# A change to a kernel

A Trainium2 kernel in Tile for eight cores. Each change is traced through the code before it is run; then its result is given, and at the end why.

## The inputs

From the reference program:

~~~python
D_MODEL = 1024
BATCH = 1
SEQ = 256
DEPTH = 2
ROPE_THETA = 10000.0
NORM_EPS = 1e-6
Q_BLOCK = 128
A_HEADS = 8
A_NOPE = 64
A_ROPE = 32
A_KV_RANK = 128
A_V_DIM = 64
A_SCALE = (A_NOPE + A_ROPE) ** -0.5
IDX_HEADS = 8
IDX_DIM = 64
TOPK_MAX = 256
B_HEADS = 4
B_QK_DIM = 64
B_V_DIM = 2 * B_QK_DIM
C_HEADS = 16
C_GROUPS = 4
C_HPG = C_HEADS // C_GROUPS
C_DIM = 64
CMP_LEN = 32
CMP_STRIDE = 16
CMP_HIDDEN = 128
SEL_BLOCK = 64
SEL_TOPN = 16
WINDOW = 512
C_Q_BLOCK = 16
D_FF = -(-8 * D_MODEL // (3 * 256)) * 256
EVEN_SPLITS = [A_HEADS * A_NOPE, A_HEADS * A_ROPE, A_KV_RANK, A_ROPE, IDX_HEADS * IDX_DIM, IDX_DIM, IDX_HEADS,
               B_HEADS * 2 * B_QK_DIM, B_HEADS * 2 * B_QK_DIM, B_HEADS * B_V_DIM]
EVEN_IN = sum(EVEN_SPLITS)
ODD_SPLITS = [C_HEADS * C_DIM] + [C_GROUPS * C_DIM] * 6 + [C_HEADS * 3]
ODD_IN = sum(ODD_SPLITS)
kernel_name = 'hybrid_dsa_diff_nsa_trunk'
_drawn_inputs = setup_float32
def setup_float32(seed: int = 0) -> dict:
    key = jax.random.key(0)
    k = jax.random.split(key, 19)
    n_even = (DEPTH + 1) // 2
    n_odd = DEPTH // 2
    out_gain = (2 * DEPTH) ** -0.5
    return {
        'x': jax.random.normal(k[0], (BATCH, SEQ, D_MODEL), jnp.float32),
        'norm_mix': _gain(k[1], (DEPTH, D_MODEL)),
        'norm_ffn': _gain(k[2], (DEPTH, D_MODEL)),
        'norm_final': _gain(k[3], (D_MODEL,)),
        'ev_w_in': _w(k[4], (n_even, D_MODEL, EVEN_IN), D_MODEL),
        'ev_kv_gain': _gain(k[5], (n_even, A_KV_RANK)),
        'ev_w_uk': _w(k[6], (n_even, A_HEADS, A_NOPE, A_KV_RANK), A_KV_RANK),
        'ev_w_uv': _w(k[7], (n_even, A_HEADS, A_KV_RANK, A_V_DIM), A_KV_RANK),
        'ev_lambda': 0.1 * jax.random.normal(k[8], (n_even, 4, B_QK_DIM), jnp.float32),
        'ev_subln': _gain(k[9], (n_even, B_V_DIM)),
        'ev_w_out': _w(k[10], (n_even, D_MODEL, D_MODEL), D_MODEL, out_gain),
        'od_w_in': _w(k[11], (n_odd, D_MODEL, ODD_IN), D_MODEL),
        'od_cmp_pe': 0.1 * jax.random.normal(k[12], (n_odd, 2, CMP_LEN, C_DIM), jnp.float32),
        'od_cmp_w1': _w(k[13], (n_odd, 2, CMP_LEN * C_DIM, CMP_HIDDEN), CMP_LEN * C_DIM),
        'od_cmp_w2': _w(k[14], (n_odd, 2, CMP_HIDDEN, C_DIM), CMP_HIDDEN),
        'od_w_out': _w(k[15], (n_odd, D_MODEL, D_MODEL), D_MODEL, out_gain),
        'ffn_w_gate': _w(k[16], (DEPTH, D_MODEL, D_FF), D_MODEL),
        'ffn_w_up': _w(k[17], (DEPTH, D_MODEL, D_FF), D_MODEL),
        'ffn_w_down': _w(k[18], (DEPTH, D_FF, D_MODEL), D_FF, out_gain),
    }
def setup_float32(seed=0):
    import zlib
    import numpy as np
    out = dict(_drawn_inputs(seed))
    spreads = {}
    factors = {'norm_mix': 3.728,
     'norm_ffn': 4.942,
     'norm_final': 9.046,
     'ev_kv_gain': 8.0,
     'ev_subln': 8.0,
     'od_cmp_pe': 14.114}
    for name, (base, spread) in spreads.items():
        noise = np.random.default_rng([zlib.crc32(name.encode()), seed]).standard_normal(out[name].shape)
        drawn = base * np.exp(spread * noise) if base else spread * noise
        out[name] = __import__('jax').numpy.asarray(drawn.astype(out[name].dtype))
    for name, factor in factors.items():
        out[name] = (out[name] * factor).astype(out[name].dtype)
    return out
def setup_inputs():
    return {k: jnp.asarray(v).astype(jnp.bfloat16) for k, v in setup_float32(0).items()}
~~~

## The kernel

This version passes the check below. Parts that the changes do not touch are left out, as marked.

~~~python
import math
from contextlib import ExitStack
import ml_dtypes
import numpy as np
from concourse import bass, mybir
from concourse.masks import make_identity
F32 = mybir.dt.float32
BF = mybir.dt.bfloat16
ALU = mybir.AluOpType
ACTF = mybir.ActivationFunctionType
AX = mybir.AxisListType
G8 = [list(range(8))]
HALF = (0, 1)
# ... lines 14 to 30 left out
def _tables():
# ... lines 32 to 40 left out
    valid = ((np.arange(2)[None, :] * 128 + p[:, None]) >= 31).astype(np.float32)
# ... lines 42 to 51 left out
    cmt = np.zeros((128, 256), np.float32)
    cmt[:15] = np.where(ok, 0.0, NEG)
    cmq = np.zeros((128, 2, 16), np.float32)
# ... lines 55 to 69 left out
def _body(tc, ins, outs):
    nc = tc.nc
    out = outs[0]
    V, S, G, PE, SY = nc.vector, nc.scalar, nc.gpsimd, nc.tensor, nc.sync
# ... lines 74 to 78 left out
    with tc.sbuf_pool(name="sb", bufs=1) as pool, \
# ... lines 80 to 83 left out
        def sb(shape, dt, name, tag=None, bufs=1):
            if tag is None:
                return pool.tile(shape, dt, name=name)
            return pool.tile(shape, dt, name=name, tag=tag, bufs=bufs)
# ... lines 88 to 92 left out
        pm, pt, pa = ps_of(pmm, "mm"), ps_of(ptr, "tr"), ps_of(pacc, "acc")
        def mm(o, l, r, start=True, stop=True):
            PE.matmul(o, l, r, start=start, stop=stop, skip_group_check=True)
# ... lines 96 to 102 left out
        def exchange(dsts, srcs, **how):
            cc, sent = group["cc"], []
            for d, f in zip(dsts, srcs):
                src, sem = f(), next(group["sems"])
                sent.append((sem, cc.remote_dma_broadcast_einops(d, src, remote_sem=sem, **how), d))
            for sem, n, d in sent:
                cc.wait_inc(sem, n, acquire=[d])
        AG = dict(repeat="R p f -> S p R f")
        A2A = dict(rearrange="R p S f -> S p R f")
# ... lines 112 to 117 left out
        got = {n: [sb([128, 8, 128], BF, f"{n}a{t}") for t in HALF] for n in ("x1", "rd0", "x2", "o1", "x3", "rd1", "x4")}
        both = lambda *names: [a[:] for n in names for a in got[n]]
        ppid = PE.partition_id()
        hoff = (ppid % 2) * 128
        spid = S.partition_id()
        S.preload_act_table(ACTF.Exp)
        x_own = sb([64, 1024], BF, "x_own")
        x_tok = sb([128, 2, 1024], BF, "x_tok")
        xr = ins["x"][0].rearrange("(t p) f -> p t f", p=128)
        gl = sb([40, 128], BF, "gl")
        wev = ins["ev_w_in"][0].rearrange("(k p) n -> p k n", p=128)
        wX = sb([128, 8, 584], BF, "wX")
        SY.dma_start(out=x_tok[:, 0, :], in_=xr[:, 0, :])
        S.dma_start(out=x_own[0:32, :], in_=ins["x"][0, bass.ds(spid * 32, 32), :])
        SY.dma_start(out=gl[0:16, :], in_=ins["norm_mix"].rearrange("l (k p) -> (l k) p", p=128))
        SY.dma_start(out=x_tok[:, 1, :], in_=xr[:, 1, :])
        for i in range(2):
            SY.dma_start(out=wX[:, 4 * i:4 * i + 4, :], in_=wev[:, 4 * i:4 * i + 4, 928:1512])
        SY.dma_start(out=gl[16:32, :], in_=ins["norm_ffn"].rearrange("l (k p) -> (l k) p", p=128))
        SY.dma_start(out=gl[32:40, :], in_=ins["norm_final"].rearrange("(k p) -> k p", p=128))
        tab = sb([128, 626], F32, "tab")
        SY.dma_start(out=tab[:], in_=d_static[:, :])
        pid = SY.partition_id()
        hb = pid // 2
        SY.dma_start(out=x_own[32:64, :], in_=ins["x"][0, bass.ds(pid * 32, 32), :])
        pcf = sb([128, 320], F32, "pcf")
        SY.dma_start(out=pcf[:], in_=d_pc[bass.ds(pid, 1), :, :].rearrange("a p f -> p (a f)"))
        pcb = sb([128, 384], BF, "pcb")
        SY.dma_start(out=pcb[:], in_=d_pcb[bass.ds(pid, 1), :, :].rearrange("a p f -> p (a f)"))
        wq = sb([128, 8, 96], BF, "wq")
        SY.dma_start(out=wq[:, :, 0:64], in_=wev[:, :, bass.ds(pid * 64, 64)])
        SY.dma_start(out=wq[:, :, 64:96], in_=wev[:, :, bass.ds(pid * 32 + 512, 32)])
        wK = sb([128, 8, 160], BF, "wK")
        SY.dma_start(out=wK[:], in_=wev[:, :, 768:928])
        wukb = sb([64, 128], BF, "wukb")
        SY.dma_start(out=wukb[:], in_=ins["ev_w_uk"][0, bass.ds(pid, 1)].rearrange("h d c -> (h d) c"))
        kvg = sb([32, 128], BF, "kvg")
        SY.dma_start(out=kvg[:], in_=ins["ev_kv_gain"][0:1, :].to_broadcast([32, 128]))
        wB = sb([128, 8, 384], BF, "wB")
        for i, o in enumerate((1512, 2024, 2536)):
            SY.dma_start(out=wB[:, :, i * 128:(i + 1) * 128], in_=wev[:, :, bass.ds(hb * 128 + o, 128)])
        sbt = sb([128, 672], BF, "sbt")
        SY.dma_start(out=sbt[:], in_=d_sbf[:, :])
        slg = sb([128, 128], BF, "slg")
        SY.dma_start(out=slg[:], in_=ins["ev_subln"][0:1, :].to_broadcast([128, 128]))
        lamb = sb([128, 256], BF, "lamb")
        SY.dma_start(out=lamb[:], in_=ins["ev_lambda"].rearrange("a i d -> a (i d)").to_broadcast([128, 256]))
        wuv = sb([128, 8, 64], BF, "wuv")
        SY.dma_start(out=wuv[:], in_=ins["ev_w_uv"][0].rearrange("h c d -> c h d"))
        xoc = sb([128, 2, 128], BF, "xoc")
        SY.dma_start(out=xoc[:], in_=xr[:, :, bass.ds(pid * 128, 128)])
        def load_ffn(l):
            wgu = sb([128, 8, 704], BF, f"wgu{l}", "wgu")
            wg, wu = wgu[:, :, 0:352], wgu[:, :, 352:704]
            SY.dma_start(out=wg, in_=ins["ffn_w_gate"][l].rearrange("(k p) n -> p k n", p=128))
            SY.dma_start(out=wu, in_=ins["ffn_w_up"][l].rearrange("(k p) n -> p k n", p=128))
            wd = sb([128, 3, 1024], BF, f"wd{l}", "wd")
            def load_down():
                SY.dma_start(out=wd[:, 0:2, :], in_=ins["ffn_w_down"][l, 0:256, :].rearrange("(k p) n -> p k n", p=128))
                SY.dma_start(out=wd[0:96, 2, :], in_=ins["ffn_w_down"][l, 256:352, :])
            return wg, wu, wd, load_down
        idb = sb([128, 128], BF, "idb")
        make_identity(nc, idb[:])
        idf = sb([128, 128], F32, "idf")
        make_identity(nc, idf[:])
        mhalf = sb([128, 4], F32, "mhalf")
        G.memset(mhalf[:], -0.5)
        onesb = sb([128, 1], BF, "onesb")
        G.memset(onesb[:], 1.0)
        biasA = sb([64, 256], BF, "biasA")
        G.memset(biasA[:], 0.0)
        zw = sb([128, 512], BF, "zw")
        V.memset(zw[:], 0.0)
        sendQ = sb([128, 8, 32], F32, "sendQ")
# ... lines 192 to 209 stand in the diff
        esel = tab[:, 384:416]
        iwm = tab[:, 416:432].rearrange("p (r h) -> p r h", r=2)
        valid = tab[:, 432:434]
        esel4 = tab[:, 434:562]
        eselg = tab[:, 562:626].rearrange("p (g q) -> p g q", g=2)
        trib, triT, r4b, cmt = sbt[:, 0:128], sbt[:, 128:256], sbt[0:64, 256:384], sbt[:, 384:640]
        cmq = sbt[:, 640:672].rearrange("p (t n) -> p t n", t=2)
# ... lines 217 to 221 left out
        def warm(n):
            pw = pt([128, 512], "pw")
            for _ in range(n):
                mm(pw[:], zw[:, 0:128], zw[:])
        def rsqrt_col(dst, ss, n, eng=V):
            shp = list(dst.shape)
            tmp = pool.tile([128, shp[1]], F32, name=f"rs{cnt[0]}")
            cnt[0] += 1
            eng.tensor_scalar(tmp[0:shp[0]], ss, 1.0 / n, EPS, ALU.mult, ALU.add)
            G.tensor_tensor(dst, tmp[0:shp[0]], mhalf[0:shp[0], 0:shp[1]], ALU.pow)
# ... lines 232 to 236 left out
        warm(3)
        pgT = pa([128, 40], "pgT", BF)
        PE.transpose(pgT[:, 0:16], gl[0:16, :], idb[0:16, 0:16])
# ... lines 240 to 244 left out
        for t in HALF:
            S.activation(junk[:], x_tok[:, t, :], ACTF.Square, accum_out=ssx[:, t:t + 1])
        xhi = sb([128, 8, 256], BF, "xhi")
        xlo = sb([128, 8, 256], BF, "xlo")
        pxs = [pm([128, 2, 256], "px", BF) for _ in range(4)]
        pxo = pa([128, 8, 32], "pxo", BF)
        def px_half(t):
            for k in range(8):
                PE.transpose(pxs[k % 4][:, k // 4, t * 128:(t + 1) * 128], x_tok[:, t, k * 128:(k + 1) * 128], idb[:])
        px_half(0)
        for k in range(8):
            PE.transpose(pxo[:, k, :], x_own[0:32, k * 128:(k + 1) * 128], idb[0:32, 0:32])
# ... lines 257 to 259 left out
        V.tensor_tensor(xof[:], pxo[:], gT[:, 0:8].unsqueeze(2).to_broadcast([128, 8, 32]), ALU.mult)
        G.tensor_copy(xoh[:, :, 0, :], xof[:])
        G.tensor_tensor(xoh[:, :, 1, :], xof[:], xoh[:, :, 0, :], ALU.subtract)
        xohf = xoh[:].rearrange("p k a q -> p k (a q)")
        for k in range(8):
            px = pxs[k % 4][:, k // 4, :]
            S.activation(xhi[:, k, :], px, ACTF.Copy, scale=gT[:, k:k + 1])
            V.scalar_tensor_tensor(xlo[:, k, :], px, gT[:, k:k + 1], xhi[:, k, :], ALU.mult, ALU.subtract)
        rsqrt_col(rx[:, 0:2], ssx[:, 0:2], 1024.0, G)
        warm(5)
        pIQ = pa([128, 336], "pIQ")
        pIK = [pa([128, 64], "pIK"), pt([128, 64], "pIK")]
        pw = pt([128, 512], "pw")
# ... lines 273 to 290 left out
        rope_parts(v4(uq[:]), v4(vq[:]), v4(pIQ[:, 0:256]), co64.unsqueeze(1).to_broadcast([128, 4, 64]),
                   so64.unsqueeze(1).to_broadcast([128, 4, 64]), 32, V)
        yiw = sb([128, 8], F32, "yiw")
        G.memset(yiw[0:64], 0.0)
# ... lines 295 to 350 left out
        S.activation(rel[:, 1, :], prs[1][:], ACTF.Relu)
        V.tensor_scalar(rel[:, 0, :], prs[0][:], 0.0, None, ALU.max)
        pg2 = pt([128, 40], "pg2", BF)
        PE.transpose(pg2[:], gl[:], idb[0:40, 0:40])
        pKo = pm([64, 160], "pKo")
        for k in range(8):
            mm(pKo[:], xohf[:, k, :], wK[:, k, :], start=(k == 0), stop=(k == 7))
        psc = pa([64, 128], "psc")
        for r in (1, 0):
            for h in HALF:
                mm(psc[h * 32:h * 32 + 32, :], ew[:, r, :], rel[:, r, h * 128:(h + 1) * 128], start=(r == 1), stop=(r == 0))
        yK = sb([64, 160], F32, "yK")
        S.activation(yK[:], pKo[:], ACTF.Copy, scale=rx[0:64, 2:3])
        S.copy(gT[:, 16:40], pg2[:, 16:40])
# ... lines 365 to 367 left out
        V.tensor_tensor(sc[:], psc[:], cown2, ALU.add)
# ... lines 369 to 382 left out
        vBr = sb([128, 3, 128], F32, "vBr")
        def brope(i, c, s, eng):
            u, v, y = (v4(a[:, i], 2) for a in (uB, vBr, yB))
            return [lambda: eng.tensor_tensor(u, y, c, ALU.mult),
                    lambda: eng.tensor_tensor(v[:, :, 0:32], y[:, :, 32:64], s[:, :, 0:32], ALU.mult),
                    lambda: eng.tensor_tensor(v[:, :, 32:64], y[:, :, 0:32], s[:, :, 32:64], ALU.mult),
                    lambda: eng.tensor_tensor(vBr[:, i], vBr[:, i], uB[:, i], ALU.add)]
        pBq = pm([128, 128], "pBq")
        def bq(ks):
            for k in ks:
                mm(pBq[:], xhi[:, k, bass.ds(hoff, 128)], wB[:, k, 0:128], start=(k == 0), stop=False)
                mm(pBq[:], xlo[:, k, bass.ds(hoff, 128)], wB[:, k, 0:128], start=False, stop=(k == 7))
        pk32 = pa([32, 160], "pk32")
        mm(pk32[:], esel[0:64, :], yK[:])
        pqn = pt([64, 256], "pqn")
        for t in range(2):
            PE.transpose(pqn[:, t * 128:(t + 1) * 128], yq[:, t, 0:64], idf[:])
        pqr = pt([32, 256], "pqr")
        for t in range(2):
            PE.transpose(pqr[:, t * 128:(t + 1) * 128], vQ[:, t, :], idf[:])
        bq(range(0, 4))
        yk32 = sb([32, 160], F32, "yk32")
        S.copy(yk32[:], pk32[:])
        ssc = sb([32, 1], F32, "ssc")
        S.activation(junk[0:32, 0:128], yk32[:, 0:128], ACTF.Square, accum_out=ssc[:])
        qTn = sb([64, 256], F32, "qTn")
        S.copy(qTn[:], pqn[:])
        S.copy(sendR[:], pqr[:].rearrange("p (s f) -> p s f", s=8))
# ... lines 411 to 413 left out
        rope_parts(v4(kro[:], 1), v4(krt[:], 1), v4(yk32[:, 128:160], 1), co32[0:32].unsqueeze(1), so32[0:32].unsqueeze(1), 16, G)
        rsqrt_col(rc[:], ssc[:], 128.0, G)
        G.tensor_tensor(kro[:], kro[:], krt[:], ALU.add)
        ckg = sb([32, 128], F32, "ckg")
        topk(range(0, 2), [lambda: None, lambda: None, lambda: V.tensor_tensor(ckg[:], yk32[:, 0:128], kvg[:], ALU.mult)])
        pql = pm([128, 256], "pql")
# ... lines 420 to 422 left out
        S.activation(ckv[:], ckg[:], ACTF.Copy, scale=rc[:])
        S.copy(sendQ[:], pql[:].rearrange("p (s f) -> p s f", s=8))
        pkT = pt([128, 64], "pkT")
        PE.transpose(pkT[:, 0:32], ckv[:], idf[0:32, 0:32])
        PE.transpose(pkT[0:32, 32:64], kro[:], idf[0:32, 0:32])
        S.activation(yB[:, 2, :], pBq[:], ACTF.Copy, scale=rxh[:])
        S.copy(sendK[:], pkT[:, 0:32])
        S.copy(sendL[:], pkT[0:32, 32:64])
        lam_init = 0.8 - 0.6 * math.exp(0.0)
        lp = sb([128, 2, 64], F32, "lp")
        lv = lamb[:].rearrange("p (a b d) -> p a b d", a=2, b=2)
        G.tensor_tensor(lp[:], lv[:, :, 0, :], lv[:, :, 1, :], ALU.mult)
        exchange([recvR[:], recvQ[:]], [lambda: sendR[:], lambda: sendQ[:]], **A2A)
        exchange([recvK[:], recvL[:]], [lambda: sendK[:], lambda: sendL[:]], **AG)
        wo0 = sb([128, 8, 128], BF, "wo0")
        G.memset(wo0[0:1, 0, 0:1], 0.0)
# ... lines 439 to 444 stand in the diff
            S.activation(junk[:, 0:64], lp[:, i, :], ACTF.Copy, accum_out=ls[:, i:i + 1])
        S.activation(le[:], ls[:], ACTF.Exp)
        pBk = [pm([128, 128], "pBk") for _ in range(2)]
        for t in HALF:
            for k in range(8):
                mm(pBk[t][:], xhi[:, k, t * 128:(t + 1) * 128], wB[:, k, 128:256], start=(k == 0), stop=False)
                mm(pBk[t][:], xlo[:, k, t * 128:(t + 1) * 128], wB[:, k, 128:256], start=False, stop=(k == 7))
            S.activation(yB[:, t, :], pBk[t][:], ACTF.Copy, scale=rx[:, t:t + 1])
        topk(range(2, 4))
        topk(range(4, 8), brope(2, ch64.unsqueeze(1).to_broadcast([128, 2, 64]), sh64.unsqueeze(1).to_broadcast([128, 2, 64]), V))
        for f in brope(0, cos64[:, 0:1, :].to_broadcast([128, 2, 64]), sin64[:, 0:1, :].to_broadcast([128, 2, 64]), G):
            f()
        nlam = sb([128, 1], F32, "nlam")
        G.tensor_tensor(nlam[:], le[:, 1:2], le[:, 0:1], ALU.subtract)
        G.tensor_scalar(nlam[:], nlam[:], -lam_init, 0.0, ALU.add, ALU.add)
        slgf = sb([128, 128], F32, "slgf")
        G.tensor_scalar(slgf[:], slg[:], 1.0 - lam_init, 0.0, ALU.mult, ALU.add)
        def fold(w, gcol, eng, ks=range(8)):
            for k in ks:
                if eng is V:
                    V.tensor_scalar(w[:, k, :], w[:, k, :], gT[:, gcol + k:gcol + k + 1], None, ALU.mult)
                else:
                    G.tensor_scalar(w[:, k, :], w[:, k, :], gT[:, gcol + k:gcol + k + 1], 1.0, ALU.mult, ALU.mult)
        fold(ffw0[0], 16, G)
        kr = brope(1, cos64[:, 1:2, :].to_broadcast([128, 2, 64]), sin64[:, 1:2, :].to_broadcast([128, 2, 64]), V)
        mhi = m8[32:64].rearrange("p a b -> p (a b)")
        mrev = bass.AP(tensor=mhi.tensor, offset=mhi.offset + 63, ap=[list(mhi.ap[0]), [-1, 64]])
# ... lines 472 to 477 left out
        V.tensor_reduce(mb[:, 0:1], mb[:], axis=AX.X, op=ALU.min)
        kr[2]()
        for h in HALF:
            V.tensor_scalar(thr[h * 32:h * 32 + 32], mb[:, 0:1], -1.0e29, None, ALU.max)
        kr[3]()
        for h in HALF:
# ... lines 484 to 486 left out
        denA, mxA, nmA, rA = (sb([128, 2], F32, n) for n in ("denA", "mxA", "nmA", "rA"))
        pA = [sb([128, 256], BF, f"pA{r}") for r in range(2)]
        qlT = recvQ[:].rearrange("p h q -> p (h q)")
        qrT = recvR[:].rearrange("p h q -> p (h q)")
        def bv(t):
            ps = pm([128, 128], "pBv")
# ... lines 493 to 504 stand in the diff
            mm(ps[:], qlT[:, r * 128:(r + 1) * 128], recvK[:], start=True, stop=False)
# ... lines 506 to 511 stand in the diff
        ckvT = sb([128, 256], F32, "ckvT")
        S.copy(ckvT[:].rearrange("p (r q) -> p r q", r=8), recvK[:])
        kbT = sb([128, 256], F32, "kbT")
        S.copy(kbT[:], pkb[:])
        for r in range(2):
            mm(sA[r][:], r4b, biasA[:], start=False, stop=True)
        sB = [pm([128, 256], "sB") for _ in range(2)]
        for m in range(2):
            mm(sB[m][:], qbT[m * 64:(m + 1) * 64, :], kbT[m * 64:(m + 1) * 64, :], start=True, stop=False)
            mm(sB[m][:], idb[:], cbh, start=False, stop=True)
        pck = pt([128, 2, 128], "pck")
        for t in range(2):
            PE.transpose(pck[:, t, :], ckvT[:, t * 128:(t + 1) * 128], idf[:])
        denB, mxB, nmB, rB = (sb([128, 2], F32, n) for n in ("denB", "mxB", "nmB", "rB"))
        pB = [sb([128, 256], BF, f"pB{m}") for m in range(2)]
        pps = [pt([128, 2, 128], "ppT", BF) for _ in range(2)]
        pTa = sb([128, 2, 2, 128], BF, "pTa")
        ckvb = sb([128, 2, 128], BF, "ckvb")
        for r in range(2):
            V.reduce_max(mxA[:, r:r + 1], sA[r][:], axis=AX.X)
            V.tensor_scalar(nmA[:, r:r + 1], mxA[:, r:r + 1], -SC, None, ALU.mult)
            S.activation(pA[r][:], sA[r][:], ACTF.Exp, scale=SC, bias=nmA[:, r:r + 1], accum_out=denA[:, r:r + 1])
        for m in range(2):
            V.reduce_max(mxB[:, m:m + 1], sB[m][:], axis=AX.X)
            V.tensor_scalar(nmB[:, m:m + 1], mxB[:, m:m + 1], -0.125, None, ALU.mult)
            S.activation(pB[m][:], sB[m][:], ACTF.Exp, scale=0.125, bias=nmB[:, m:m + 1], accum_out=denB[:, m:m + 1])
            V.reciprocal(rA[:, m:m + 1], denA[:, m:m + 1])
            V.tensor_scalar(pA[m][:], pA[m][:], rA[:, m:m + 1], None, ALU.mult)
            for kt in range(2):
# ... lines 541 to 546 stand in the diff
        pTb = sb([128, 2, 2, 128], BF, "pTb")
        for m in range(2):
            for kt in range(2):
                PE.transpose(pbt[m][:, kt, :], pB[m][:, kt * 128:(kt + 1) * 128], idb[:])
        pol = pm([128, 256], "pol")
        for r in range(2):
            for kt in range(2):
                mm(pol[:, r * 128:(r + 1) * 128], ckvb[:, kt, :], pTa[:, r, kt, :], start=(kt == 0), stop=(kt == 1))
        S.copy(pTb[:, 0], pbt[0][:])
        V.tensor_copy(pTb[:, 1], pbt[1][:])
        pob = pm([128, 2, 128], "pob")
        for m in (1, 0):
            for kt in range(2):
                mm(pob[:, m], pTb[:, m, kt, :], vB[:, kt, :], start=(kt == 0), stop=(kt == 1))
        olT = sb([128, 256], BF, "olT")
        S.copy(olT[:], pol[:])
# ... lines 563 to 568 left out
        V.scalar_tensor_tensor(ob[:], pob[:, 0], rB[:, 0:1], ob1[:], ALU.mult, ALU.add)
        poa = pm([128, 4, 32], "poa")
        for h in range(8):
            mm(poa[(h % 2) * 64:(h % 2) * 64 + 64, h // 2, :], wuv[:, h, :], olT[:, h * 32:(h + 1) * 32])
        oaT = sb([128, 4, 32], BF, "oaT")
        S.copy(oaT[:], poa[:])
        warm(4)
# ... lines 576 to 581 stand in the diff
            V.tensor_tensor(obg[:], ob[:], slgf[:], ALU.mult)
            obn = sb([128, 128], BF, "obn")
            V.tensor_scalar(obn[:], obg[:], rb[:], None, ALU.mult)
            pobT = pt([128, 128], "pobT", BF)
            PE.transpose(pobT[:], obn[:], idb[:])
            obT = sb([128, 128], BF, "obT")
            V.tensor_copy(obT[:], pobT[:])
            return obT[:]
        exchange([oaAll[:], obAll[:]], [lambda: oaT[:].rearrange("p a f -> p (a f)"), ob_part], **AG)
        pxr = pt([128, 256], "pxr", BF)
        for t in range(2):
            PE.transpose(pxr[:, t * 128:(t + 1) * 128], xoc[:, t, :], idb[:])
        xo = sb([128, 256], F32, "xo")
        S.copy(xo[:], pxr[:])
        oav = oaAll[:].rearrange("p r (a f) -> p r a f", a=4)
        fold(ffw0[1], 16, V)
        def share(name, part):
            xa = got[name]
            xf = [sb([128, 128], F32, f"{name}{t}") for t in HALF]
            def src(t):
                def f():
                    ps, res = part(t)
                    xb = sb([128, 128], BF, f"{name}b{t}")
                    V.tensor_tensor(xb[:], ps, res, ALU.add)
                    V.tensor_tensor(xf[t][:], ps, res, ALU.add)
                    return xb[:]
                return f
            exchange([a[:] for a in xa], [src(t) for t in HALF], **AG)
            return xf, xa
        def squares(name, xa, t):
            sq = sb([128, 8, 128], BF, f"{name}sq{t}", "sq", 2)
            V.tensor_tensor(sq[:, 0:5], xa[t][:, 0:5], xa[t][:, 0:5], ALU.mult)
            S.activation(sq[:, 5:8], xa[t][:, 5:8], ACTF.Square)
            return sq
        def row_rstd(name, sq, t):
            ps = pt([128, 1], f"{name}ss")
            for k in range(8):
                mm(ps[:], sq[:, k, :], onesb[:], start=(k == 0), stop=(k == 7))
            r = sb([128, 1], F32, f"{name}r{t}")
            rsqrt_col(r[:], ps[:], 1024.0)
            return r
        def ffn(l, xa, w, xres, fill, loads):
            wg, wu, wd = w[0:3]
            loads()
            sq = [squares(f"f{l}", xa, t) for t in HALF]
            pg, pu, r = [], [], []
            def up(t, ww, name):
                ps = pm([128, 352], name)
                for k in range(8):
                    mm(ps[:], xa[t][:, k, :], ww[:, k, :], start=(k == 0), stop=(k == 7))
                return ps
            acts = [sb([128, 352], BF, f"a{l}{t}", "aa", 2) for t in HALF]
            actT = [sb([128, 3, 128], BF, f"actT{l}{t}", f"actT{t}") for t in HALF]
            def act(t):
                sg = sb([128, 352], F32, f"sg{l}{t}", "sg", 2)
                S.activation(sg[:], pg[t][:], ACTF.Silu, scale=r[t][:])
                V.scalar_tensor_tensor(acts[t][:], pu[t][:], r[t][:], sg[:], ALU.mult, ALU.mult)
            def tr(t):
                pT = pt([128, 3, 128], "pactT", BF)
                for i, (o, n) in enumerate(FCH):
                    PE.transpose(pT[0:n, i, :], acts[t][:, o:o + n], idb[:])
# ... lines 643 to 650 stand in the diff
                            mm(ps[:, n, :], wd[0:sz, i, (n4 * 4 + n) * 128:(n4 * 4 + n + 1) * 128], actT[t][0:sz, i, :],
                               start=(i == 0), stop=(i == 2))
                    (S.copy if n4 else V.tensor_copy)(pd[t][:, n4 * 4:n4 * 4 + 4, :], ps[:])
                return pd[t][:]
            pg.append(up(0, wg, "pg"))
            r.append(row_rstd(f"f{l}", sq[0], 0))
            pu.append(up(0, wu, "pu"))
            act(0)
            pg.append(up(1, wg, "pg"))
            r.append(row_rstd(f"f{l}", sq[1], 1))
            tr(0)
# ... lines 662 to 679 stand in the diff
            ps = pm([128, 128], "pmix")
            for k in range(4):
                mm(ps[:], wo0[:, k, :], oav[:, 4 * t:4 * t + 4, k, :], start=(k == 0), stop=False)
            for j in range(4):
                mm(ps[:], wo0[:, 4 + j, :], obAll[:, 2 * j + t, :], start=False, stop=(j == 3))
            return ps[:], xo[:, t * 128:(t + 1) * 128]
        warm(2)
        S.preload_act_table(ACTF.Silu)
# ... lines 688 to 708 stand in the diff
            ppe = pt([128, 32], "ppe", BF)
            PE.transpose(ppe[:], pel[:], idb[0:32, 0:32])
            S.copy(peT[:], ppe[:])
            pbi = pt([128, 2], "pbi")
            for i in range(2):
                for l in range(16):
                    mm(pbi[:, i:i + 1], cw1[:, i, l, :], peT[:, i * 16 + l:i * 16 + l + 1], start=(l == 0), stop=(l == 15))
# ... lines 716 to 723 stand in the diff
        SY.dma_start(out=wo1[:], in_=ins["od_w_out"][0].rearrange("(k p) n -> p k n", p=128))
# ... lines 725 to 733 stand in the diff
        t1 = sb([128, 2, 320], BF, "t1")
        rtb = sb([128, 2, 128], BF, "rtb")
        G.tensor_copy(rtb[:], ropet[:, :, 0:128])
        gt = sb([128, 2, 6], F32, "gt")
        rh = sb([128, 2], F32, "rh")
        cT = sb([128, 2, 128], BF, "cT")
        sqm = [squares("m1", x2a, t) for t in HALF]
        p1 = [pm([128, 512], "p1") for _ in HALF]
        pgt, r1 = [], []
        def in_proj(t, ks):
            for k in ks:
                mm(p1[t][:], x2a[t][:, k, :], w1[:, k, 0:512], start=(k == 0), stop=(k == 7))
        def gates(t):
            pg = pt([128, 6], "pgate")
            for k in range(8):
                mm(pg[:], x2a[t][:, k, :], w1[:, k, 512:518], start=(k == 0), stop=(k == 7))
            pgt.append(pg)
        def rotate(t):
            S.activation(y1[:, t, :], p1[t][:, 0:320], ACTF.Copy, scale=r1[t][:])
            y5, yr5, t5 = (a[:, t].rearrange("p (w d) -> p w d", w=5) for a in (y1, yr1, t1))
            rope_parts(t5, yr5, y5, rtb[:, t:t + 1, 0:64].to_broadcast([128, 5, 64]),
                       rtb[:, t:t + 1, 64:128].to_broadcast([128, 5, 64]), 32, V)
            V.tensor_tensor(yr1[:, t], yr1[:, t], t1[:, t], ALU.add)
            S.activation(yvc[:, t, :], p1[t][:, 448:512], ACTF.Copy, scale=r1[t][:])
            V.tensor_scalar(rh[:, t:t + 1], r1[t][:], 0.5, None, ALU.mult)
        def values(t):
            S.activation(va[:, t, :, 0:64], v4(p1[t][:, 320:448], 2), ACTF.Copy, scale=r1[t][:])
            S.activation(gt[:, t, :], pgt[t][:], ACTF.Tanh, scale=rh[:, t:t + 1])
        pTq, pTc = [], []
        def transposes(t):
            pT = pa([64, 4, 128], "pqkT", BF)
            for i in range(4):
                PE.transpose(pT[:, i, :], yr1[:, t, i * 64:(i + 1) * 64], idb[:])
            pC = pt([64, 2, 128], "pcT", BF)
            PE.transpose(pC[:, 0, :], yr1[:, t, 256:320], idb[:])
            PE.transpose(pC[:, 1, :], yvc[:, t, :], idb[:])
            pTq.append(pT)
            pTc.append(pC)
        def spread(t, eng):
# ... lines 773 to 780 stand in the diff
            S.copy(cT[64:128, :, t * 64:(t + 1) * 64], pcv[:, :, :, 1])
        in_proj(0, range(0, 2))
        r1.append(row_rstd("m1", sqm[0], 0))
        in_proj(0, range(2, 8))
        gates(0)
        rotate(0)
        in_proj(1, range(0, 3))
        r1.append(row_rstd("m1", sqm[1], 1))
        in_proj(1, range(3, 6))
        values(0)
        transposes(0)
        in_proj(1, range(6, 8))
# ... lines 793 to 820 stand in the diff
                mm(phd[:, i, :], cw1[:, i, l, :], cT[:, i, l:l + 113:8], start=(l == 0), stop=(l == 15))
# ... lines 822 to 911 stand in the diff
        o1a = got["o1"]
        S.preload_act_table(ACTF.Silu)
        exchange([a[:] for a in o1a], [lambda: o_part(0), lambda: o_part(1)], **AG)
        fold(ffw1[0], 24, V)
        fold(ffw1[1], 24, V, range(0, 4))
        fold(ffw1[1], 24, G, range(4, 8))
        warm(4)
        dg = sb([128, 8, 128], BF, "dg")
        for k in range(8):
            G.tensor_scalar(dg[:, k, :], idb[:], gT[:, 32 + k:33 + k], 1.0, ALU.mult, ALU.mult)
        def part3(t):
            ps = pm([128, 128], "pm1")
            for k in range(8):
                mm(ps[:], wo1[:, k, :], o1a[t][:, k, :], start=(k == 0), stop=(k == 7))
            return ps[:], x2[t][:]
        x3, x3a = share("x3", part3)
        open_group(both("rd1", "x4"))
        warm(4)
        part4 = ffn(1, x3a, ffw1, lambda t: x3[t][:], lambda: warm(3), lambda: None)
        x4, x4a = share("x4", part4)
        group["stack"].close()
        warm(5)
        outr = out[0].rearrange("(t p) f -> p t f", p=128)
        sqf = [squares("fin", x4a, t) for t in HALF]
        rf = [row_rstd("fin", sqf[t], t) for t in HALF]
        for t in HALF:
            pf = [pm([128, 512], "pf") for _ in range(2)]
# ... lines 939 to 942 left out
            S.activation(of[:, 0:512], pf[0][:], ACTF.Copy, scale=r[:])
            V.tensor_scalar(of[:, 512:1024], pf[1][:], r[:], None, ALU.mult)
            SY.dma_start(out=outr[:, t, 0:512], in_=of[:, 0:512])
            SY.dma_start(out=outr[:, t, 512:1024], in_=of[:, 512:1024])
~~~

## The check

Each version is built for the chip and then run in the instruction-level simulator with its race detector on. The run must end, and the outputs must be finite and agree with the reference within bounds. A version can fail by a data race, a semaphore race, a deadlock, NaN or inf, wrong values, a read of memory that it has not written, or a refusal by the build. The simulator fills memory that was never written with NaN and refuses most reads of bytes that still belong to an earlier tile. Tile gives a tile its slot at its first write; tiles of one tag take their slots in the order in which the code first writes them, while other ready work may be reordered; a deadlock over slots is found when the kernel is built.

## Change 1, to the kernel above

~~~diff
--- before.py
+++ after.py
@@ -192,18 +192,19 @@
         sendR = sb([32, 8, 32], BF, "sendR")
         qa = sb([128, 2, 256], BF, "qa")
         V.memset(qa[64:128], 0.0)
-        ka = sb([128, 4, 256], BF, "ka")
-        kca = sb([128, 2, 15], BF, "kca")
-        for u in range(4):
-            G.tensor_copy(ka[64:128, u, :], idb[64:128, 64 + u:65 + u].to_broadcast([64, 256]))
+        ka = sb([128, 2, 256], BF, "ka")
+        kca = sb([128, 15], BF, "kca")
+        gev = sb([128, 2, 32], BF, "gev")
+        pcq = sb([128, 2, 2, 32], BF, "pcq")
+        vcg = sb([64, 2, 65], BF, "vcg")
+        for a in (ka[64:128], kca[64:128], gev[:], pcq[:], vcg[:]):
+            G.memset(a, 0.0)
         for h in range(2):
-            G.tensor_copy(kca[64:128, h, :], idb[64:128, 96 + h:97 + h].to_broadcast([64, 15]))
+            G.memset(vcg[h * 32:h * 32 + 32, h, 64:65], 1.0)
         sendK = sb([128, 32], F32, "sendK")
         sendL = sb([32, 32], BF, "sendL")
         va = sb([128, 2, 2, 65], BF, "va")
         V.memset(va[:, :, :, 64:65], 1.0)
-        vcg = sb([15, 65], BF, "vcg")
-        V.memset(vcg[:, 64:65], 1.0)
         ropet = tab[:, 0:384].rearrange("p (t c) -> p t c", t=2)
         cos64, sin64 = ropet[:, :, 0:64], ropet[:, :, 64:128]
         cos32, sin32 = ropet[:, :, 128:160], ropet[:, :, 160:192]
@@ -439,6 +440,24 @@
         SY.dma_start(out=wo0[:], in_=ins["ev_w_out"][0].rearrange("(k p) n -> p k n", p=128))
         ffw0 = load_ffn(0)
         ffw0[3]()
+        wod = ins["od_w_in"][0].rearrange("(k p) n -> p k n", p=128)
+        w1 = sb([128, 8, 518], BF, "w1")
+        cw1 = sb([128, 2, 16, 128], BF, "cw1")
+        cw2 = sb([128, 2, 64], BF, "cw2")
+        pel = sb([32, 128], BF, "pel")
+        wo1 = sb([128, 8, 128], BF, "wo1")
+        SY.dma_start(out=w1[:, :, 0:128], in_=wod[:, :, bass.ds(pid * 128, 128)])
+        W1B = ((128, 1536), (192, 2048), (256, 1024), (320, 1792), (384, 2304), (448, 1280))
+        def load_w1(pieces):
+            for dst, o in pieces:
+                G.memset(w1[0:1, 0, dst:dst + 1], 0.0)
+                SY.dma_start(out=w1[:, :, dst:dst + 64], in_=wod[:, :, bass.ds(hb * 64 + o, 64)])
+        def load1():
+            load_w1(W1B[1:])
+            SY.dma_start(out=w1[:, :, 512:518], in_=wod[:, :, bass.ds(pid * 6 + 2560, 6)])
+            SY.dma_start(out=cw1[:, 0], in_=ins["od_cmp_w1"][0, 0].rearrange("(l p) e -> p l e", p=128))
+            SY.dma_start(out=pel[:], in_=ins["od_cmp_pe"][0].rearrange("i (l m) d -> (i l) (m d)", m=2))
+            SY.dma_start(out=cw2[:], in_=ins["od_cmp_w2"][0].rearrange("i e d -> e i d"))
         ls = sb([128, 2], F32, "ls")
         le = sb([128, 2], F32, "le")
         for i in range(2):
@@ -493,12 +512,6 @@
             for k in range(8):
                 mm(ps[:], xhi[:, k, t * 128:(t + 1) * 128], wB[:, k, 256:384], start=(k == 0), stop=(k == 7))
             S.activation(vB[:, t, :], ps[:], ACTF.Copy, scale=rx[:, t:t + 1])
-        bv(0)
-        bv(1)
-        pqb = pt([128, 128], "pqb")
-        PE.transpose(pqb[:], vBr[:, 2, :], idf[:])
-        qbT = sb([128, 128], F32, "qbT")
-        S.copy(qbT[:], pqb[:])
         sA = []
         for r in range(2):
             ps = pa([128, 256], "sA")
@@ -506,6 +519,11 @@
             sA.append(ps)
         for r in range(2):
             mm(sA[r][:], qrT[:, r * 128:(r + 1) * 128], recvL[:], start=False, stop=False)
+        pqb = pt([128, 128], "pqb")
+        PE.transpose(pqb[:], vBr[:, 2, :], idf[:])
+        bv(0)
+        qbT = sb([128, 128], F32, "qbT")
+        S.copy(qbT[:], pqb[:])
         pkb = pt([128, 256], "pkb")
         for t in range(2):
             PE.transpose(pkb[:, t * 128:(t + 1) * 128], vBr[:, t, :], idf[:])
@@ -541,6 +559,7 @@
                 PE.transpose(pps[m][:, kt, :], pA[m][:, kt * 128:(kt + 1) * 128], idb[:])
             if m == 0:
                 S.copy(ckvb[:], pck[:])
+                bv(1)
         S.copy(pTa[:, 0], pps[0][:])
         V.tensor_copy(pTa[:, 1], pps[1][:])
         pbt = [pa([128, 2, 128], "pbT", BF) for _ in range(2)]
@@ -576,6 +595,7 @@
         ssb = sb([128, 1], F32, "ssb")
         S.activation(junk[:, 0:128], ob[:], ACTF.Square, accum_out=ssb[:])
         def ob_part():
+            load_w1(W1B[:1])
             rb = sb([128, 1], F32, "rb")
             rsqrt_col(rb[:], ssb[:], 128.0)
             obg = sb([128, 128], F32, "obg")
@@ -643,8 +663,8 @@
                 V.tensor_copy(actT[t][:, 0:2, :], pT[:, 0:2, :])
                 S.copy(actT[t][0:96, 2, :], pT[0:96, 2, :])
             pd = [sb([128, 8, 128], BF, f"pd{l}{t}", f"pd{t}") for t in HALF]
-            def down(t):
-                for n4 in range(2):
+            def down(t, ns=(0, 1)):
+                for n4 in ns:
                     ps = pm([128, 4, 128], "pdn")
                     for n in range(4):
                         for i, (o, sz) in enumerate(FCH):
@@ -662,18 +682,19 @@
             pu.append(up(1, wu, "pu"))
             act(1)
             rd = got[f"rd{l}"]
+            def first():
+                down(0, (0,))
+                tr(1)
+                return down(0, (1,))
             def second():
-                tr(1)
                 o = down(1)
                 fill()
                 return o
-            exchange([a[:] for a in rd], [lambda: down(0), second], **A2A)
+            exchange([a[:] for a in rd], [first, second], **A2A)
             def part(t):
                 ps = pm([128, 128], "prd")
                 for c in range(8):
                     mm(ps[:], idb[:], rd[t][:, c, :], start=(c == 0), stop=(c == 7))
-                if t == 0:
-                    warm(3)
                 return ps[:], xres(t)
             return part
         def part1(t):
@@ -688,21 +709,6 @@
         x1, x1a = share("x1", part1)
         open_group(both("rd0", "x2", "o1", "x3"))
         warm(4)
-        wod = ins["od_w_in"][0].rearrange("(k p) n -> p k n", p=128)
-        w1 = sb([128, 8, 518], BF, "w1")
-        cw1 = sb([128, 2, 16, 128], BF, "cw1")
-        cw2 = sb([128, 2, 64], BF, "cw2")
-        pel = sb([32, 128], BF, "pel")
-        wo1 = sb([128, 8, 128], BF, "wo1")
-        def load1():
-            G.memset(w1[0:1, 0, 0:1], 0.0)
-            SY.dma_start(out=w1[:, :, 0:128], in_=wod[:, :, bass.ds(pid * 128, 128)])
-            for dst, o in ((128, 1536), (192, 2048), (256, 1024), (320, 1792), (384, 2304), (448, 1280)):
-                SY.dma_start(out=w1[:, :, dst:dst + 64], in_=wod[:, :, bass.ds(hb * 64 + o, 64)])
-            SY.dma_start(out=w1[:, :, 512:518], in_=wod[:, :, bass.ds(pid * 6 + 2560, 6)])
-            SY.dma_start(out=cw1[:, 0], in_=ins["od_cmp_w1"][0, 0].rearrange("(l p) e -> p l e", p=128))
-            SY.dma_start(out=pel[:], in_=ins["od_cmp_pe"][0].rearrange("i (l m) d -> (i l) (m d)", m=2))
-            SY.dma_start(out=cw2[:], in_=ins["od_cmp_w2"][0].rearrange("i e d -> e i d"))
         peT = sb([128, 32], BF, "peT")
         hbias = sb([128, 2], F32, "hbias")
         def fill0():
@@ -716,8 +722,9 @@
             S.copy(hbias[:], pbi[:])
         def fill1():
             warm(3)
-            fold(w1, 8, V, range(0, 4))
+            fold(w1, 8, V, range(0, 5))
         part2 = ffn(0, x1a, ffw0, lambda t: x1[t][:], fill1, load1)
+        fold(w1, 8, G, range(5, 8))
         x2, x2a = share("x2", part2)
         G.memset(cw1[0:1, 1, 0, 0:1], 0.0)
         SY.dma_start(out=cw1[:, 1], in_=ins["od_cmp_w1"][0, 1].rearrange("(l p) e -> p l e", p=128))
@@ -725,9 +732,7 @@
         ffw1 = load_ffn(1)
         ffw1[3]()
         S.preload_act_table(ACTF.Exp)
-        fold(w1, 8, V, range(4, 6))
-        fold(w1, 8, G, range(6, 8))
-        warm(5)
+        warm(2)
         y1 = sb([128, 2, 320], BF, "y1")
         yvc = sb([128, 2, 64], BF, "yvc")
         yr1 = sb([128, 2, 320], BF, "yr1")
@@ -773,8 +778,7 @@
             tk = slice(t * 128, (t + 1) * 128)
             cp = S.copy if eng is S else eng.tensor_copy
             cp(qa[0:64, :, tk], pTq[t][:, 0:2, :])
-            cp(ka[0:64, 0:2, tk], pTq[t][:, 2:4, :])
-            G.tensor_copy(ka[0:64, 2:4, tk], ka[0:64, 0:2, tk])
+            cp(ka[0:64, :, tk], pTq[t][:, 2:4, :])
         def spread_c(t):
             pcv = pTc[t][:].rearrange("p i (n m) -> p i n m", m=2)
             S.copy(cT[0:64, :, t * 64:(t + 1) * 64], pcv[:, :, :, 0])
@@ -793,28 +797,23 @@
         rotate(1)
         spread(0, S)
         gates(1)
+        spread_c(0)
+        values(1)
+        G.tensor_scalar(gt[:], gt[:], 0.5, 0.5, ALU.mult, ALU.add)
+        gv = gt[:].rearrange("p t (h b) -> p t h b", h=2)
+        G.tensor_tensor(gv[:, :, :, 0], gv[:, :, :, 0], valid.unsqueeze(2).to_broadcast([128, 2, 2]), ALU.mult)
         pS0 = pm([128, 4, 128], "s0")
-        pS1 = [pm([128, 2, 256], "s1") for _ in range(2)]
         mx1 = sb([128, 2, 4], F32, "mx1")
-        nm1 = sb([128, 2, 4], BF, "nm1")
+        nm1 = sb([128, 2, 4], F32, "nm1")
         for u in range(4):
             mm(pS0[:, u, :], qa[:, u // 2, 0:128], ka[:, u % 2, 0:128], start=True, stop=False)
             mm(pS0[:, u, :], idb[:], trib, start=False, stop=True)
-        spread_c(0)
+        fill0()
         transposes(1)
+        V.reduce_max(mx1[:, 0, :], pS0[:], axis=AX.X)
+        spread_c(1)
         spread(1, V)
-        V.reduce_max(mx1[:, 0, :], pS0[:], axis=AX.X)
-        V.tensor_scalar(nm1[:, 0, :], mx1[:, 0, :], -1.0, None, ALU.mult)
-        spread_c(1)
-        values(1)
-        for u in range(4):
-            o = pS1[u // 2][:, u % 2, :]
-            mm(o, qa[:, u // 2, 128:256], ka[:, u % 2, :], start=True, stop=False)
-            mm(o[:, 128:256], idb[:], trib, start=False, stop=True)
-        for h in range(2):
-            V.reduce_max(mx1[:, 1, 2 * h:2 * h + 2], pS1[h][:], axis=AX.X)
-        V.tensor_scalar(nm1[:, 1, :], mx1[:, 1, :], -1.0, None, ALU.mult)
-        fill0()
+        V.tensor_scalar(nm1[:, 0, :], mx1[:, 0, :], -0.125, None, ALU.mult)
         phd = pm([128, 2, 15], "phd")
         for i in range(2):
             for l in range(16):
@@ -822,90 +821,98 @@
         hd = sb([128, 2, 15], F32, "hd")
         h2 = sb([128, 2, 15], F32, "h2")
         th = sb([128, 2, 15], F32, "th")
-        ge = sb([128, 2, 15], BF, "ge")
-        for i in range(2):
-            S.activation(hd[:, i, :], phd[:, i, :], ACTF.Identity, bias=hbias[:, i:i + 1])
-        G.tensor_tensor(h2[:], hd[:], hd[:], ALU.mult)
-        G.tensor_scalar(h2[:], h2[:], 0.044715, 1.0, ALU.mult, ALU.add)
-        G.tensor_tensor(h2[:], h2[:], hd[:], ALU.mult)
+        ge = sb([128, 15], BF, "ge")
+        V.tensor_tensor(hd[:], phd[:], hbias[:].unsqueeze(2).to_broadcast([128, 2, 15]), ALU.add)
+        V.tensor_tensor(h2[:], hd[:], hd[:], ALU.mult)
+        V.tensor_scalar(h2[:], h2[:], 0.044715, 1.0, ALU.mult, ALU.add)
+        V.tensor_tensor(h2[:], h2[:], hd[:], ALU.mult)
+        p0 = sb([128, 4, 128], BF, "p0")
+        p1e = sb([128, 4, 256], BF, "p1e")
+        for u in range(2):
+            S.activation(p0[:, u, :], pS0[:, u, :], ACTF.Exp, scale=0.125, bias=nm1[:, 0, u:u + 1])
         S.activation(th[:], h2[:], ACTF.Tanh, scale=math.sqrt(2.0 / math.pi))
-        pnm = pt([128, 256], "pnm", BF)
-        for t in HALF:
-            PE.transpose(pnm[64:68, t * 128:(t + 1) * 128], nm1[:, t, :], idb[:])
-        V.tensor_copy(qa[64:68], pnm[64:68].unsqueeze(1).to_broadcast([4, 2, 256]))
-        V.scalar_tensor_tensor(ge[:], th[:], 1.0, hd[:], ALU.add, ALU.mult)
-        pTs = []
-        def scores(u):
-            h = u // 2
-            ps = pm([128, 384], "sT")
-            mm(ps[:, 0:256], ka[:, u, 0:128], qa[:, h, :], start=True, stop=False)
-            mm(ps[:, 0:128], idb[:], triT, start=False, stop=True)
-            mm(ps[:, 256:384], ka[:, u, 128:256], qa[:, h, 128:256], start=True, stop=False)
-            mm(ps[:, 256:384], idb[:], triT, start=False, stop=True)
-            p = sb([128, 384], BF, f"p1{u}")
-            S.activation(p[:], ps[:], ACTF.Exp, scale=0.125)
-            pTs.append(p)
-        scores(0)
+        for u in range(2, 4):
+            S.activation(p0[:, u, :], pS0[:, u, :], ACTF.Exp, scale=0.125, bias=nm1[:, 0, u:u + 1])
+        pS1 = []
+        for h in range(2):
+            ps = pm([128, 2, 256], "s1")
+            for b in range(2):
+                mm(ps[:, b, :], qa[:, h, 128:256], ka[:, b, :], start=True, stop=False)
+                mm(ps[:, b, 128:256], idb[:], trib, start=False, stop=True)
+            pS1.append(ps)
+        V.scalar_tensor_tensor(ge[:], th[:, 0], 1.0, hd[:, 0], ALU.add, ALU.mult)
+        bc = lambda a: a.unsqueeze(1).to_broadcast([128, 2, 15])
+        V.scalar_tensor_tensor(gev[:, :, 0:15], bc(th[:, 1]), 1.0, bc(hd[:, 1]), ALU.add, ALU.mult)
         pkc = pt([64, 15], "pkc")
-        mm(pkc[:], cw2[:, 0, :], ge[:, 0, :])
-        pvc = pa([15, 64], "pvc")
-        mm(pvc[:], ge[:, 1, :], cw2[:, 1, :])
-        V.tensor_scalar(kca[0:64], pkc[:].unsqueeze(1).to_broadcast([64, 2, 15]), 0.5, None, ALU.mult)
-        V.tensor_scalar(vcg[:, 0:64], pvc[:], 0.5, None, ALU.mult)
-        scores(1)
-        psq = pm([128, 2, 2, 16], "psq")
-        for t in HALF:
-            for h in range(2):
-                mm(psq[:, t, h, 0:15], qa[:, h, t * 128:(t + 1) * 128], kca[:, h, :], start=True, stop=False)
-                mm(psq[:, t, h, 0:15], idb[:], cmq[:, t, 0:15], start=False, stop=True)
+        mm(pkc[:], cw2[:, 0, :], ge[:])
+        pvc = pa([64, 64], "pvc")
+        mm(pvc[:], gev[:].rearrange("p a b -> p (a b)"), cw2[:, 1, :])
+        for h in range(2):
+            V.reduce_max(mx1[:, 1, 2 * h:2 * h + 2], pS1[h][:], axis=AX.X)
+            V.tensor_scalar(nm1[:, 1, 2 * h:2 * h + 2], mx1[:, 1, 2 * h:2 * h + 2], -0.125, None, ALU.mult)
+            for b in range(2):
+                u = 2 * h + b
+                S.activation(p1e[:, u, :], pS1[h][:, b, :], ACTF.Exp, scale=0.125, bias=nm1[:, 1, u:u + 1])
+            if h == 0:
+                V.tensor_scalar(kca[0:64], pkc[:], 0.5, None, ALU.mult)
+                psq = pm([128, 2, 2, 16], "psq")
+                for t in HALF:
+                    for g in range(2):
+                        mm(psq[:, t, g, 0:15], qa[:, g, t * 128:(t + 1) * 128], kca[:], start=True, stop=False)
+                        mm(psq[:, t, g, 0:15], idb[:], cmq[:, t, 0:15], start=False, stop=True)
+        for h in range(2):
+            V.tensor_scalar(vcg[h * 32:h * 32 + 32, h, 0:64], pvc[h * 32:h * 32 + 32, :], 0.5, None, ALU.mult)
         mxc = sb([128, 2, 2], F32, "mxc")
-        nmc = sb([128, 2, 2], BF, "nmc")
+        pcs = sb([128, 2, 2, 15], F32, "pcs")
         V.reduce_max(mxc[:], psq[:, :, :, 0:15], axis=AX.X)
-        V.tensor_scalar(nmc[:], mxc[:], -1.0, None, ALU.mult)
-        pnc = pt([2, 256], "pnc", BF)
-        for t in HALF:
-            PE.transpose(pnc[:, t * 128:(t + 1) * 128], nmc[:, t, :], idb[:])
-        nmcT = sb([2, 256], BF, "nmcT")
-        V.tensor_copy(nmcT[:], pnc[:])
-        scores(2)
-        scores(3)
-        V.tensor_scalar(gt[:], gt[:], 0.5, 0.5, ALU.mult, ALU.add)
-        gv = gt[:].rearrange("p t (h b) -> p t h b", h=2)
-        V.tensor_tensor(gv[:, :, :, 0], gv[:, :, :, 0], valid.unsqueeze(2).to_broadcast([128, 2, 2]), ALU.mult)
-        psT = pt([15, 2, 256], "psT")
-        for h in range(2):
-            mm(psT[:, h, :], kca[:, h, :], qa[:, h, :], start=True, stop=False)
-            mm(psT[:, h, :], idb[:, 0:15], cmt, start=False, stop=False)
-            mm(psT[:, h, :], idb[0:2, h:h + 1].to_broadcast([2, 15]), nmcT[:], start=False, stop=True)
-        pce = sb([15, 2, 256], BF, "pce")
-        S.activation(pce[:], psT[:], ACTF.Exp, scale=0.125)
+        V.tensor_tensor(pcs[:], psq[:, :, :, 0:15], mxc[:].unsqueeze(3).to_broadcast([128, 2, 2, 15]), ALU.subtract)
+        S.activation(pcq[:, :, :, 0:15], pcs[:], ACTF.Exp, scale=0.125)
+        pT0 = sb([128, 4, 128], BF, "pT0")
+        pT1 = sb([128, 4, 2, 128], BF, "pT1")
+        ppt = pt([128, 4, 128], "pp0", BF)
+        for u in range(4):
+            PE.transpose(ppt[:, u, :], p0[:, u, :], idb[:])
+        V.tensor_copy(pT0[:], ppt[:])
         po = [pa([128, 4, 65], "po") for _ in HALF]
         for u in range(4):
-            b = u % 2
-            mm(po[0][:, u, :], pTs[u][:, 0:128], va[:, 0, b, :])
-            mm(po[1][:, u, :], pTs[u][:, 128:256], va[:, 0, b, :], start=True, stop=False)
-            mm(po[1][:, u, :], pTs[u][:, 256:384], va[:, 1, b, :], start=False, stop=True)
+            mm(po[0][:, u, :], pT0[:, u, :], va[:, 0, u % 2, :])
+        for h in range(2):
+            ppt = pt([128, 2, 2, 128], "pp1", BF)
+            for b in range(2):
+                for kt in range(2):
+                    PE.transpose(ppt[:, b, kt, :], p1e[:, 2 * h + b, kt * 128:(kt + 1) * 128], idb[:])
+            (S.copy if h else V.tensor_copy)(pT1[:, 2 * h:2 * h + 2], ppt[:])
+            if h == 0:
+                pcT = pm([64, 2, 128], "pceT", BF)
+                for t in HALF:
+                    PE.transpose(pcT[:, t, :], pcq[:, t].rearrange("p h n -> p (h n)"), idb[:])
+                pce = sb([64, 2, 128], BF, "pce")
+                V.tensor_copy(pce[:], pcT[:])
         poc = pm([128, 2, 2, 65], "poc")
         for t in HALF:
-            for h in range(2):
-                mm(poc[:, t, h, :], pce[:, h, t * 128:(t + 1) * 128], vcg[:])
+            mm(poc[:, t].rearrange("p h d -> p (h d)"), pce[:, t, :], vcg[:].rearrange("p h d -> p (h d)"))
+        for u in range(4):
+            for kt in range(2):
+                mm(po[1][:, u, :], pT1[:, u, kt, :], va[:, kt, u % 2, :], start=(kt == 0), stop=(kt == 1))
         tm = sb([128, 2, 3, 2, 64], BF, "tm")
         cf = sb([128, 2, 2, 3], F32, "cf")
         cfv = cf[:].rearrange("p t h b -> p t b h")
-        for t in HALF:
+        def weigh(t):
             c = cfv[:, t, 1:3, :]
             pv = po[t][:].rearrange("p (h b) d -> p b h d", h=2)
             V.reciprocal(c, pv[:, :, :, 64])
             V.tensor_tensor(c, c, gv[:, t].rearrange("p h b -> p b h")[:, 1:3, :], ALU.mult)
             V.tensor_tensor(tm[:, t, 1:3], pv[:, :, :, 0:64], c.unsqueeze(3).to_broadcast([128, 2, 2, 64]), ALU.mult)
+        weigh(0)
         c = cf[:, :, :, 0]
         V.reciprocal(c, poc[:, :, :, 64])
         V.tensor_tensor(c, c, gv[:, :, :, 0], ALU.mult)
         V.tensor_tensor(tm[:, :, 0], poc[:, :, :, 0:64], c.unsqueeze(3).to_broadcast([128, 2, 2, 64]), ALU.mult)
+        weigh(1)
         def o_part(t):
             pso = pm([128, 128], "pso")
-            for b in (1, 2, 0):
-                mm(pso[:], tm[:, t, b].rearrange("p h d -> p (h d)"), idb[:], start=(b == 1), stop=(b == 0))
+            for b in ((0, 1, 2) if t else (1, 2, 0)):
+                mm(pso[:], tm[:, t, b].rearrange("p h d -> p (h d)"), idb[:], start=(b == 1 - t), stop=(b == 2 * t))
             o1 = sb([128, 128], BF, f"o1{t}")
             (V.tensor_copy if t else S.copy)(o1[:], pso[:])
             return o1[:]
~~~

### Trace

1. The diff in order.
 - Setup: `ka` [128,2,256], `kca` [128,15], new `gev`, `pcq`, `vcg` [64,2,65], zeroed on `G`, with ones in `vcg`.
 - `w1`, `cw1`, `cw2`, `pel`, `wo1` and their loads move earlier; `load_w1(W1B)` is split.
 - `bv(0)`, `bv(1)` and `pqb` move (tags mm and tr).
 - `ob_part` issues one `w1` piece.
 - ffn: `down(t, ns)`, `first`/`second`, one `warm(3)` gone.
 - `w1` folds are split 0–4 on `V` and 5–7 on `G`.
 - `spread` loses the `ka` duplicate; `fill0`, `values(1)` and gate math move.
 - Attention scores change from transposed to row form: `p0`, `p1e`, `pT0`, `pT1`, `pcs`, `pcq`, `pce`.
 - `weigh` and the `o_part` order change.

2. Is every byte of `w1` loaded? The early DMA writes columns 0:128. `W1B[:1]` writes 128:192 in `ob_part`. `W1B[1:]` writes 192:256, 256:320, 320:384, 384:448, 448:512, and `load1` adds 512:518. That is all 518. Each one-element memset at `dst` precedes a DMA that covers it. The folds cover k = 0–4 in `fill1` and 5–7 after `ffn(0)`, each once, before `in_proj`. `cw1[:, 1]` is loaded after `share("x2")` and `fill0` now follows that line. Nothing is missing.

3. Does moving `bv(1)` starve a slot? `pxs` holds four live mm tiles, so that tag has at least four slots. At `bv(1)` the mm tiles are `sB[0]`, `sB[1]` and then `pBv`, which is three. On tr, `pck` and `pps[0]` are live; `pps[1]` is first written at m = 1, after `S.copy(ckvb[:], pck[:])`. `vB[:, 1]` is written before `pob` reads it, and `pqb` is copied to `qbT` before `sB`. Closed.

4. ffn order. `first` runs `down(0,(0,))` with n4 = 0, then `tr(1)`, then `down(0,(1,))`, which returns `pd[0][:]` with both halves written. `tr(1)` needs `acts[1]`, written by `act(1)` earlier. `second` then uses `actT[1]`. Both sources still arrive in the order of `rd`, so the exchange keeps its pairing. The removed `warm(3)` has no reader.

5. tr slots around the moved `fill0` (`pIK` and `pw` suggest two). `pgate` 0 is freed by `values(0)`, `pcT` 0 by `spread_c(0)`, `pgate` 1 by `values(1)`; then `ppe`, `pbi`, `pcT` 1, freed by `spread_c(1)`; then `pkc`, freed by the `kca` write; then `pp0` and two `pp1`. Each holder's last reader is written before a third tile is first written. No cycle forms.

6. mm and acc slots. mm: `p1[0]`, `p1[1]`, `pS0`, `phd` fill four. `s1` h = 0 and h = 1 take the two `p1` slots, freed by `rotate` and `values`. `psq` takes one freed by the `hd` add or the `p0` exps; `pceT` and `poc` follow readers of `pS0`, `s1` or `psq` that are all earlier. acc: `pqkT` 1 is freed by `spread(1, V)`, `pvc` by the `vcg` writes, and `po[0]`, `po[1]` come after both. No tile waits on later code.

7. Are the zero rows right? `ka[64:128]`, `kca[64:128]` and `qa[64:128]` are all memset to 0, so the 128-row contraction adds 0 from the upper half. The lower half of `ka` comes from `pTq[:, 2:4]` for both t. `kca[0:64]` is 0.5 of `pkc` [64,15]. Every byte of the operands is written before its first matmul.

8. PSUM flags in the new groups. In an `s1` bank, b = 0 starts columns 0:256 and adds `trib` at 128:256, then b = 1 starts 256:512. The second start clears bits over the bank (the Trainium skill's PSUM page), but not data, and group b = 0 is complete by then. `psq` runs its four start/stop pairs one after another, as do `po[1]`'s u groups. No group is left open across a start.

9. Does the max subtraction stay right? `nm1` is now F32 with −0.125·max and the exp has scale 0.125, so it computes exp(0.125(s − max)). `mx1[:, 0]` takes four u over 128 keys; `mx1[:, 1]` takes two per h over 256 keys. `pT0[:, u]` with `va[:, 0, u % 2]` gives [128 q, 65], and `pT1[:, u, kt]` with `va[:, kt, u % 2]` likewise, where u = 2h + b as `weigh` expects.

10. Compressed branch. `gev` is 64 columns: 15 live, 17 zero, twice. `pvc` rows 0–14 and 32–46 hold the same values, the rest 0. `vcg` gets rows 0:32 in block h = 0 and 32:64 in h = 1, other blocks 0, and column 64 is 1 on the own rows. `pcq` [128,2,2,32] has live entries 0:15 and zeros after. `pceT` [64,2,128] is the transpose of 64 columns. For t = 1, `poc[:, 1]` is [128,130] from [64,128] and [64,130], so the denominator is the sum of 15 exps. A fully masked row has difference about 0 and denominator about 15, finite, and `valid` zeroes its gate.

11. Operands. `hd` reads `phd` from PSUM and `hbias` from SBUF; `pcs` reads `psq` and `mxc`. The Trainium skill's PSUM page limits VectorE to one PSUM tensor input and bars GpSimd from PSUM. The new `G` ops on `gt`, `w1` and the memsets are all SBUF. The `vcg` writes start at partitions 0 and 32 on both sides. Transposes write BF into BF PSUM tiles, contiguous with even counts.

12. Is a gate read early? `G.tensor_scalar(gt...)` follows both `values`, which write `gt[:, 0]` and `gt[:, 1]`. `weigh(0)`, then `cf[..., 0]`, then `weigh(1)` write all of `tm`. `o_part(0)` runs 1, 2, 0 with start at 1 and stop at 0; `o_part(1)` runs 0, 1, 2 with start at 0 and stop at 2. Correct both times.

13. Space. Additions are about 6 KiB for `p0`, `p1e`, `pT0`, `pT1`; about 6 KiB goes with the four `p1` tiles (3 KiB), half of `ka`, `nmcT` and half of `pce`, less small new tiles. Growth is near 1 to 2 KiB; the full total cannot be formed, as some allocations are unprinted.

14. Weighing. No fault follows from the printed lines. The riskiest new access is the padded 64-row product of `pce` and `vcg`, closed by `G.memset(a, 0.0)` over `gev`, `pcq` and `vcg`. The forecast is a pass, with leftover doubt on unprinted pool sizes.

Verdict before the run: it passes the check (chance of passing: 85 in 100).

### Result

The version passed the check.

## Why change 1 passed

A near version deadlocked:

~~~text
concourse.bass_interp.DeadlockException: Deadlock detected!
Tile ppe86_1174 (needed by I-1175, InstMatmult from kernel.py::716) is waiting for a slot of tag 'tr' of pool 'ptr' (bufs=2); all of that tag's slots are held by pcT84_1151, pgate85_1165.
If the tiles on a line above must be live at the same time, raise bufs= for their tag or give some of them another tag.
Core 0, ins I-1176, InstTensorCopy from kernel.py::717 deadlocked waiting for instruction I-1175, InstMatmult from kernel.py::716 to complete in instruction I-1176
Core 0, ins I-1178, InstMatmult from kernel.py::95 deadlocked waiting for instruction I-1176, InstTensorCopy from kernel.py::717 to complete in instruction I-1178
[cut]
~~~

From that version to this one:

~~~diff
--- before.py
+++ after.py
@@ -798,5 +798,4 @@
         spread(0, S)
         gates(1)
-        fill0()
         spread_c(0)
         values(1)
@@ -810,4 +809,5 @@
             mm(pS0[:, u, :], qa[:, u // 2, 0:128], ka[:, u % 2, 0:128], start=True, stop=False)
             mm(pS0[:, u, :], idb[:], trib, start=False, stop=True)
+        fill0()
         transposes(1)
         V.reduce_max(mx1[:, 0, :], pS0[:], axis=AX.X)
~~~

The most breakable place is the new position of `fill0()`. Its `ppe` and `pbi` come from `pt`, tag 'tr', which the message says has two slots. `pcT` of `transposes(0)` is last read by `spread_c(0)`, and `pgate` of `gates(1)` by the Tanh in `values(1)`.

In the passing version `spread_c(0)` and `values(1)` are written before `fill0()`, so both slots have their last readers ahead of `ppe`. `pbi` follows, and `pcT` of `transposes(1)` then needs one slot, which `S.copy(peT[:], ppe[:])` or `S.copy(hbias[:], pbi[:])`, both written before it, frees.

The near version put `fill0()` straight after `gates(1)`. Its message says `ppe86_1174` waits for a slot of 'tr' held by `pcT84_1151` and `pgate85_1165`. I-1176, the copy out of `ppe`, waits on I-1175, and the matmul I-1178 waits on that copy. The releasing reads were written after `fill0()`; likely they stood behind that blocked copy on ScalarE. The message is cut before it shows this.

The deciding rule comes from the stated slot behaviour and the message: same-tag tiles take slots at their first writes in code order, so with two slots at least one holder's last reader must be able to run before a third tile gets a slot; in the near version neither could.

On a chip. No chip run of this version is shown, and a pass in the simulator leaves that open.

The trace in hindsight. The forecast was right. Step 5 decided it: it lists the 'tr' tiles in order and puts `spread_c(0)` and `values(1)` ahead of `ppe`; its slot count of two, a guess from `pIK` and `pw`, is confirmed by the message.

Step 1 is false where it says that the loads of `cw1`, `cw2`, `pel` and `wo1` move earlier: their tiles and the definition of `load1` do, but `load1` is still called through `ffn(0, ...)` and the load of `wo1` keeps its place; only the loads of `w1[:, :, 0:128]` and of the `W1B[:1]` piece are issued earlier.

Step 13 is false in one number: "about 6 KiB goes". The four old p tiles give 3072 bytes, half of `ka` 1024, `nmcT` 512 and half of `pce` 512: 5120 bytes, or 5 KiB. Its net growth of 1 to 2 KiB still holds with the small new tiles.

Step 3's "at least four slots" for mm is inferred from `pxs`. Step 10's fully masked row rests on the left-out `NEG`. The pass settles the doubt about space and pool sizes.

To carry over. When a helper that writes PSUM tiles is moved among tiles of the same tag, list that tag's holders at the new place and check that, where they fill all of its slots, at least one holder's last reader is written before the helper's first write.
